# A change to a kernel

A Trainium2 kernel in Tile. Each change is traced through the code before it is run; then its result is given, and at the end why.

## The inputs

From the reference program:

~~~python
D_MODEL = 1024
BATCH = 1
SEQ = 512
DEPTH = 2
HEAD_DIM = 64
A_HEADS = 4
A_KV_HEADS = 2
B_HEADS = 6
C_HEADS = 6
D_MIX = (A_HEADS + B_HEADS + C_HEADS) * HEAD_DIM
D_FF = 2816
GRID_W = 64
ROPE_THETA = 10000.0
Q_BLOCK = 128
DIL_PAIRS = ((128, 1), (512, 4), (2048, 16))
REL_BUCKETS = 32
REL_MAX_DIST = 1024
CONV_K = 5
CHUNK = 64
NORM_EPS = 1e-6
NEG_INF = -1e30
A_QW = A_HEADS * HEAD_DIM
A_KVW = A_KV_HEADS * HEAD_DIM
B_W = B_HEADS * HEAD_DIM
C_W = C_HEADS * HEAD_DIM
IN_SIZES = (A_QW, A_KVW, A_KVW, B_W, B_W, B_W, C_W, C_W, C_W, C_W, 2 * C_HEADS, 2 * C_HEADS)
N_IN = sum(IN_SIZES)
IN_SPLITS = [int(s) for s in np.cumsum(IN_SIZES)[:-1]]
kernel_name = 'hymba_style_hybrid_encoder'
F32 = jnp.float32
_drawn_inputs = setup_inputs
def setup_inputs(seed: int = 0) -> dict:
    key = jax.random.key(seed)
    ks = iter(jax.random.split(key, 40))
    L = DEPTH
    def nrm(shape, scale):
        return jax.random.normal(next(ks), shape, F32) * scale
    def gain(shape):
        return 1.0 + 0.02 * jax.random.normal(next(ks), shape, F32)
    x = nrm((BATCH, SEQ, D_MODEL), 1.0)
    rel_bias = nrm((REL_BUCKETS, B_HEADS), 0.5)
    ffn1_norm = gain((L, D_MODEL))
    ffn1_w_gate = nrm((L, D_MODEL, D_FF), D_MODEL ** -0.5)
    ffn1_w_up = nrm((L, D_MODEL, D_FF), D_MODEL ** -0.5)
    ffn1_w_down = nrm((L, D_FF, D_MODEL), D_FF ** -0.5)
    mix_norm = gain((L, D_MODEL))
    w_in = nrm((L, D_MODEL, N_IN), D_MODEL ** -0.5)
    a_q_norm = gain((L, HEAD_DIM))
    a_k_norm = gain((L, HEAD_DIM))
    b_q_norm = gain((L, HEAD_DIM))
    b_k_norm = gain((L, HEAD_DIM))
    c_conv = nrm((L, CONV_K, 3 * C_W), CONV_K ** -0.5)
    c_A_log = jnp.log(jax.random.uniform(next(ks), (L, 2, C_HEADS), F32, 1.0, 16.0))
    dt = jnp.exp(jax.random.uniform(next(ks), (L, 2, C_HEADS), F32, math.log(1e-3), math.log(1e-1)))
    c_dt_bias = dt + jnp.log(-jnp.expm1(-dt))
    c_out_norm = gain((L, HEAD_DIM))
    w_out = nrm((L, D_MIX, D_MODEL), D_MIX ** -0.5)
    ffn2_norm = gain((L, D_MODEL))
    ffn2_w_gate = nrm((L, D_MODEL, D_FF), D_MODEL ** -0.5)
    ffn2_w_up = nrm((L, D_MODEL, D_FF), D_MODEL ** -0.5)
    ffn2_w_down = nrm((L, D_FF, D_MODEL), D_FF ** -0.5)
    return {'x': x, 'rel_bias': rel_bias,
            'ffn1_norm': ffn1_norm, 'ffn1_w_gate': ffn1_w_gate, 'ffn1_w_up': ffn1_w_up, 'ffn1_w_down': ffn1_w_down,
            'mix_norm': mix_norm, 'w_in': w_in,
            'a_q_norm': a_q_norm, 'a_k_norm': a_k_norm, 'b_q_norm': b_q_norm, 'b_k_norm': b_k_norm,
            'c_conv': c_conv, 'c_A_log': c_A_log, 'c_dt_bias': c_dt_bias, 'c_out_norm': c_out_norm,
            'w_out': w_out,
            'ffn2_norm': ffn2_norm, 'ffn2_w_gate': ffn2_w_gate, 'ffn2_w_up': ffn2_w_up, 'ffn2_w_down': ffn2_w_down}
def setup_inputs(seed=0):
    import zlib
    import numpy as np
    out = dict(_drawn_inputs(seed))
    spreads = {}
    factors = {'ffn1_norm': 4.0,
     'mix_norm': 3.01,
     'a_q_norm': 8.0,
     'a_k_norm': 8.0,
     'b_q_norm': 8.0,
     'b_k_norm': 8.0,
     'c_out_norm': 5.896,
     'ffn2_norm': 5.136}
    for name, (base, spread) in spreads.items():
        noise = np.random.default_rng([zlib.crc32(name.encode()), seed]).standard_normal(out[name].shape)
        drawn = base * np.exp(spread * noise) if base else spread * noise
        out[name] = __import__('jax').numpy.asarray(drawn.astype(out[name].dtype))
    for name, factor in factors.items():
        out[name] = (out[name] * factor).astype(out[name].dtype)
    return out
~~~

## The kernel

This version passes the check below. Parts that the changes do not touch are left out, as marked.

~~~python
from contextlib import ExitStack, nullcontext
import math
import numpy as np
import concourse.bass as bass
import concourse.tile as tile
from concourse import mybir
F32 = mybir.dt.float32
F32R = mybir.dt.float32r
BF16 = mybir.dt.bfloat16
I32 = mybir.dt.int32
AF = mybir.ActivationFunctionType
ALU = mybir.AluOpType
AX = mybir.AxisListType.X
PSUM = bass.MemoryType.PSUM
DRAM = bass.MemoryType.DRAM
P = 128
T = 512
D = 1024
FF = 2816
KD = D // P
NT = T // P
NL = 2
# ... lines 23 to 30 stand in the diff
GATES, DECAYS = 5, 5
EPS = 1e-6
NEG = -1e30
NLINE = 2 * T - 1
NWIN = T + 3 * P
CONST_COLS = {}
_off = 0
# ... lines 38 to 57 left out
    same = (m // 64) == (j // 64)
# ... lines 59 to 96 left out
class Body:
# ... lines 98 to 111 left out
    def open_work(self):
        self.work = ExitStack()
        side = {"side": "right", "reuse_waits": "tile"}
# ... lines 115 to 120 left out
    def load_x(self):
        src = self.a["x"] if self.saved is None else self.saved
        self.x_scope = self.tc.tile_pool(name="x", bufs=KD, side="right", reuse_waits="tile")
# ... lines 124 to 151 left out
    def build_lines(self, ps=None):
        nc = self.nc
        self.line = self.dram.tile([6, P * (2 * T + 1)], F32, name="line")
        one = self.dram.tile([6, NLINE], F32, name="oneline")
        with self.tc.tile_pool(name="lines", bufs=1) as lp, (nullcontext(ps) if ps else self.banks("lp")) as ps:
# ... lines 157 to 164 left out
            row = lp.tile([6, NLINE], F32, name="row")
# ... lines 166 to 171 left out
        for h in range(6):
            dst = self.line[h:h + 1, :].rearrange("o (p n) -> (o p) n", n=2 * T + 1)[:, 0:NLINE]
            nc.scalar.dma_start(out=dst, in_=one[h:h + 1, :].to_broadcast([P, NLINE]))
    def weight(self, src, n, tiles=None):
        nc = self.nc
        if tiles is None:
            raw = self.wp.tile([P, n], F32, name="wraw", tag="wraw", bufs=2)
# ... lines 179 to 182 left out
        with self.tc.high_priority():
            nc.sync.dma_start(out=raw, in_=src)
            nc.scalar.activation(out=hi, in_=raw, func=AF.Copy)
            nc.vector.tensor_tensor(out=lo, in0=raw, in1=hi, op=ALU.subtract)
        return hi, lo
    def mm3(self, out, w, x, first, last):
        nc = self.nc
        nc.tensor.matmul(out=out, lhsT=w[0], rhs=x[0], start=first, stop=False)
        nc.tensor.matmul(out=out, lhsT=w[0], rhs=x[1], start=False, stop=False)
        nc.tensor.matmul(out=out, lhsT=w[1], rhs=x[0], start=False, stop=last)
    def rsqrt(self, y, v, t):
# ... lines 194 to 196 left out
        nc.vector.tensor_scalar(out=y.bitcast(I32), in0=t.bitcast(I32), scalar1=-1.0, scalar2=float(0x5F3759DF),
                                op0=ALU.mult, op1=ALU.add)
        for _ in range(3):
            nc.vector.tensor_tensor(out=t, in0=y, in1=y, op=ALU.mult)
            nc.vector.scalar_tensor_tensor(out=t, in0=t, scalar=-0.5, in1=v, op0=ALU.mult, op1=ALU.mult)
            nc.vector.scalar_tensor_tensor(out=y, in0=t, scalar=1.5, in1=y, op0=ALU.add, op1=ALU.mult)
    def norm_add(self, n, i):
# ... lines 204 to 207 left out
        n["hi"] = nc.scalar.activation(out=hi, in_=x, func=AF.Copy, scale=g)
        nc.vector.scalar_tensor_tensor(out=lo, in0=x, scalar=g, in1=hi, op0=ALU.mult, op1=ALU.subtract)
        n["x"].append((hi, lo))
        if i == 0:
            n["acc"] = self.npool.tile([P, T], F32, name="acc")
            nc.gpsimd.tensor_tensor(out=n["acc"], in0=x, in1=x, op=ALU.mult)
        else:
# ... lines 215 to 223 stand in the diff
                                 rhs=self.ones[:, 0:1], start=True, stop=True)
        v = self.npool.tile([P, NT], F32, name="nv")
        t = self.npool.tile([P, NT], F32, name="nt")
# ... lines 227 to 233 stand in the diff
        r = self.npool.tile([P, T], F32, name="rstd")
        nc.vector.tensor_copy(out=r, in_=pr)
        n["rstd"], n["rcol"] = r, col
    def banks(self, name):
        return self.tc.tile_pool(name=name, bufs=4, space=PSUM, reuse_waits="tile")
    def ffn(self, n, wgu, wd, nxt):
        nc, tc = self.nc, self.tc
        scope = lambda name, bufs: tc.tile_pool(name=name, bufs=bufs, reuse_waits="tile")
        with scope("fs", 2) as fs, scope("fh", max(FGROUPS)) as fh, self.banks("fp") as ps:
            f0 = 0
            for gi, ng in enumerate(FGROUPS):
                hs = []
                for f in range(f0, f0 + ng):
                    if self.hold and f == 3:
                        self.build_lines(ps)
                    pp = []
                    for which in range(2):
                        hold = self.tc.issue_after(self.hold) if self.hold and f + which == 1 else nullcontext()
                        with hold:
                            hi, lo = self.weight(wgu[f, :, which], D)
                        p = ps.tile([P, T], F32, name="pg", tag="mm")
                        pp.append(p)
                        for k in range(KD):
                            c = slice(k * P, k * P + P)
                            self.mm3(p, (hi[:, c], lo[:, c]), n["x"][k], k == 0, k == KD - 1)
                        if which == 0:
                            if f == 0:
                                self.norm_end(n, ps)
# ... lines 262 to 266 left out
                    nc.vector.tensor_tensor(out=h, in0=pp[1], in1=s, op=ALU.mult)
                    hh = fh.tile([P, T], F32R, name="hh")
                    hl = fh.tile([P, T], F32R, name="hl")
                    nc.scalar.activation(out=hh, in_=h, func=AF.Copy)
                    nc.vector.tensor_tensor(out=hl, in0=h, in1=hh, op=ALU.subtract)
                    hs.append((hh, hl))
                for dm in range(KD):
                    hi, lo = self.weight(wd[dm, :, f0 * P:(f0 + ng) * P], ng * P)
                    p = ps.tile([P, T], F32, name="pd", tag="mm")
                    for j in range(ng):
                        c = slice(j * P, j * P + P)
                        self.mm3(p, (hi[:, c], lo[:, c]), hs[j], j == 0, j == ng - 1)
                    nc.vector.scalar_tensor_tensor(out=self.x[dm], in0=p, scalar=0.5, in1=self.x[dm],
                                                   op0=ALU.mult, op1=ALU.add)
                    if gi == len(FGROUPS) - 1 and nxt is not None:
# ... lines 282 to 285 left out
    def mixer(self, n, l, sm, nxt):
        def scope(name, **kw):
            return self.tc.tile_pool(name=name, bufs=1, reuse_waits="tile", **kw)
        right = {"side": "right"}
        with scope("mix") as mp:
            m = Mixer(self, n, l, sm, mp)
            aux = scope("aux", space=PSUM)
            m.ps = aux.__enter__()
# ... lines 294 to 332 stand in the diff
                    self.open_work()
                    self.load_x()
                    with scope("outp", space=PSUM, **right) as pp:
                        m.project_out(pp, qkvp, nxt)
class Mixer:
# ... lines 338 to 344 stand in the diff
        hi, lo = w
        p = pp.tile([P, T], F32, name="pc", tag="mm", bufs=self.nmm)
        for kk in range(KD):
            c = slice(kk * rows, kk * rows + rows)
            self.k.mm3(p[0:rows], (hi[:, c], lo[:, c]), self.n["x"][kk], kk == 0, kk == KD - 1)
        return p
    def silu(self, pool, out, half, bufs=2):
        nc = self.nc
        t = pool.tile([P, T], F32, name="tanh", bufs=bufs)
        nc.scalar.activation(out=t, in_=half, func=AF.Tanh)
        nc.vector.scalar_tensor_tensor(out=out, in0=t, scalar=1.0, in1=half, op0=ALU.add, op1=ALU.mult)
    def conv(self, pp, pool, ct):
        k, nc, n = self.k, self.nc, self.n
        p = self.columns(pp, k.weight(k.a["w_c"][self.l, ct], D), P)
        xb = pool.tile([P, T + 4], F32, name="xb", bufs=2)
# ... lines 360 to 362 left out
        y = pool.tile([P, T], F32, name="cs", bufs=9)
        taps = self.sm["conv"] if ct < 6 else self.half
        w = lambda j: taps[:, ct * 5 + j:ct * 5 + j + 1]
        nc.scalar.activation(out=y, in_=xb[:, 0:T], func=AF.Copy, scale=w(0))
        for j in range(1, 5):
            nc.vector.scalar_tensor_tensor(out=y, in0=xb[:, j:j + T], scalar=w(j), in1=y, op0=ALU.mult, op1=ALU.add)
        if ct < 6:
            nc.scalar.activation(out=y, in_=y, func=AF.Silu)
        else:
            self.silu(pool, y, y)
        return y
# ... lines 374 to 380 stand in the diff
        nc.vector.tensor_tensor(out=ab, in0=p[0:24], in1=n["rstd"][0:24], op=ALU.mult)
        self.ab = ab
        pss = pp.tile([P, T], F32, name="pss")
        cs = []
        for ct in range(6):
            y = self.conv(pp, pool, ct)
            cs.append(y)
            sq = pool.tile([P, T], F32, name="sqc", bufs=2)
            nc.scalar.activation(out=sq, in_=y, func=AF.Square)
            for t in range(NT):
                for r in (0, 64):
                    nc.tensor.matmul(out=pss[r:r + 64, t * 12 + 2 * ct:t * 12 + 2 * ct + 2],
                                     lhsT=sq[:, t * P + r:t * P + r + 64], rhs=c["heads"], start=True, stop=True)
# ... lines 394 to 400 left out
        cs = [self.conv(pp, pool, ct) for ct in range(6, 9)]
        self.delta_values(cs)
    def project_z(self, pp, pool):
        k, nc, n = self.k, self.nc, self.n
        self.z = self.mp.tile([P, 3, T], F32, name="z")
        for j in range(3):
            p = self.columns(pp, k.weight(k.a["w_c"][self.l, 9 + j], D), P)
# ... lines 408 to 410 left out
    def delta_gates(self, pool):
        nc, mp, c, sm = self.nc, self.mp, self.c, self.sm
        ident = c["ident"]
        pt = self.aux("pabt")
# ... lines 415 to 422 left out
        sh = [P, m, 6]
        both = [P, 2, NT, 6]
# ... lines 425 to 466 left out
        self.step = mp.tile([P, 2, 8, 6], F32, name="step")
        self.lstep = mp.tile([P, 8, 2, 3], F32, name="lstep")
# ... lines 469 to 476 left out
    def delta_keys(self, pool, cs, pss):
        nc, mp, c, k = self.nc, self.mp, self.c, self.k
        self.kq = [mp.tile([P, 2, 8, 64], F32, name=f"kq{p}") for p in range(3)]
        ssq = pool.tile([P, NT, 12], F32, name="ssq")
        wide = pool.tile([P, NT, 32], F32, name="rq")
        nc.gpsimd.memset(wide, 0.0)
        rq = wide[:, :, 0:12]
        tmp = pool.tile([P, NT, 12], F32, name="rt")
        nc.vector.tensor_scalar(out=ssq, in0=pss[:, 0:48].rearrange("p (t h) -> p t h", h=12), scalar1=EPS, scalar2=None,
                                op0=ALU.add)
        k.rsqrt(rq, ssq, tmp)
        nc.vector.tensor_scalar(out=rq[:, :, 0:6], in0=rq[:, :, 0:6], scalar1=0.125, scalar2=None, op0=ALU.mult)
        rows = self.aux("prq")
        for t in range(NT):
            nc.tensor.transpose(out=rows[0:32, t * P:t * P + P], in_=wide[:, t], identity=c["ident"])
        both = pool.tile([64, T], F32R, name="rqr")
        nc.scalar.activation(out=both[0:32], in_=rows[0:32], func=AF.Copy)
        nc.vector.tensor_tensor(out=both[32:64], in0=rows[0:32], in1=both[0:32], op=ALU.subtract)
        chunks = lambda ap: ap.rearrange("p (c i) -> p c i", i=64)
        for a in range(2):
            for pr in range(3):
                ct = 3 * (1 - a) + pr
                p = self.aux("pR")
                nc.tensor.matmul(out=p, lhsT=k.pick[:, ct * P:ct * P + P], rhs=both, start=True, stop=True)
                nc.vector.tensor_tensor(out=self.kq[pr][:, a], in0=chunks(p), in1=chunks(cs[ct]), op=ALU.mult)
    def delta_updates(self, pool):
        nc, c = self.nc, self.c
        self.kd = [self.mp.tile([P, NT, 384], F32, name=f"kd{d}") for d in range(2)]
        hd = lambda ap: ap.rearrange("p (h d) -> p h d", d=64)
        for t in range(NT):
            p = self.aux("pt")
            for pr in range(3):
                nc.tensor.transpose(out=p[:, pr * P:pr * P + P], in_=self.kq[pr][:, 0, 2 * t:2 * t + 2].rearrange("p c i -> p (c i)"), identity=c["ident"])
            for d in range(2):
                tau = t if d == 0 else 3 - t
                nc.vector.tensor_tensor(out=hd(self.kd[d][:, t]), in0=hd(p[:, 0:384]),
                                        in1=self.ek[:, d, tau].unsqueeze(2).to_broadcast([P, 6, 64]), op=ALU.mult)
    def delta_values(self, cs):
        nc = self.nc
        self.vs = self.mp.tile([P, 8, 384], F32, name="vs")
        for t in range(NT):
            p = self.aux("pt")
            for pr in range(3):
                nc.tensor.transpose(out=p[:, pr * P:pr * P + P], in_=cs[pr][:, t * P:t * P + P], identity=self.c["ident"])
# ... lines 521 to 528 stand in the diff
        self.dec = []
        for t in range(NT):
            for d in range(2):
                sfx = "_f" if d == 0 else "_r"
                tau = t if d == 0 else 3 - t
                gt = dec.tile(sh, F32, name="gt", bufs=2)
                nc.gpsimd.tensor_tensor(out=gt, in0=self.g[:, d, tau].unsqueeze(2).to_broadcast(sh),
                                        in1=c["tri64" + sfx].unsqueeze(1).to_broadcast(sh), op=ALU.mult)
                pe = self.aux("pe")
# ... lines 538 to 540 left out
                nc.tensor.matmul(out=pv, lhsT=k.ident16, rhs=k.mask16[:, d].unsqueeze(1).to_broadcast(sh),
                                 start=False, stop=True)
                de = dec.tile(sh, F32, name="de", bufs=8)
                nc.scalar.activation(out=de, in_=pv, func=AF.Exp)
                db = dec.tile(sh, F32, name="db", bufs=8)
                nc.gpsimd.tensor_tensor(out=db, in0=de, in1=self.nbeta[:, d, tau].unsqueeze(2).to_broadcast(sh),
                                        op=ALU.mult)
                self.dec.append((de, db))
    def delta_systems(self):
        nc, mp = self.nc, self.mp
        self.Y = [mp.tile([P, NT, 6, 64], F32, name=f"Y{d}") for d in range(2)]
        self.A = [mp.tile([P, NT, 6, 64], F32, name=f"A{d}") for d in range(2)]
        for t in range(NT):
            for par in range(2):
                pgq = self.aux("pgq")
                hb = slice(64 * par, 64 * par + 64)
                for pr in range(3):
                    for hf in range(2):
                        kq = self.kq[pr]
                        nc.tensor.matmul(out=pgq[64 * hf:64 * hf + 64, pr * P:pr * P + P],
                                         lhsT=kq[hb, 0, 2 * t + hf], rhs=kq[hb, :, 2 * t + hf],
                                         start=True, stop=True)
                pv = pgq[:, 0:384].rearrange("p (h a i) -> p h a i", a=2, i=64)
                for d in range(2):
                    de, db = self.dec[2 * t + d]
                    nc.vector.tensor_tensor(out=self.Y[d][:, t, par::2], in0=pv[:, :, 0], in1=db[:, par::2], op=ALU.mult)
                    nc.vector.tensor_tensor(out=self.A[d][:, t, par::2], in0=pv[:, :, 1], in1=de[:, par::2], op=ALU.mult)
    def delta_solve(self, pool):
        nc, k = self.nc, self.k
        dma = nc.sync
        nb = NT * 6
        n96 = 4 * nb
        X = pool.tile([P, nb, 32], F32, name="X")
        block = lambda y, b: y[32 * b:32 * b + 32].rearrange("p t h i -> p (t h) i")[:, :, 32 * (b % 2):32 * (b % 2) + 32]
        fm = "b s j i -> (b s) j i"
# ... lines 576 to 590 stand in the diff
            shp = [n96, 2, na, nz]
# ... lines 592 to 610 stand in the diff
        parts = []
        for hf in range(2):
            for d in range(2):
                a, b = 64 * hf + 32 * d, 64 * hf + 32 * (1 - d)
                parts.append((self.Y[d], slice(a, a + 32), slice(b, b + 32), slice(32 * (1 - d), 32 * (1 - d) + 32)))
        turns = [(q, divmod(q, 6)) for q in range(12)]
        for tp in range(2):
            p1 = self.aux("pp1")
            for q, (t, h) in turns:
                t += 2 * tp
                for y, ra, rb, cols in parts:
                    nc.tensor.matmul(out=p1[rb, q * 32:q * 32 + 32], lhsT=y[ra, t, h, cols], rhs=X[ra, t * 6 + h],
                                     start=True, stop=True)
            ps = pool.tile([P, 384], F32, name="p1s")
            nc.scalar.activation(out=ps, in_=p1[:, 0:384], func=AF.Copy)
            p2 = self.aux("pp2")
            for q, (t, h) in turns:
                t += 2 * tp
                for y, ra, rb, cols in parts:
                    nc.tensor.matmul(out=p2[ra, q * 32:q * 32 + 32], lhsT=ps[rb, q * 32:q * 32 + 32],
                                     rhs=y[rb, t, h, cols], start=True, stop=True)
            for y, ra, rb, cols in parts:
                dst = y[ra, 2 * tp:2 * tp + 2].rearrange("p t h i -> p (t h) i")[:, :, cols]
                nc.scalar.activation(out=dst, in_=p2[ra, 0:384].rearrange("p (q i) -> p q i", i=32), func=AF.Copy)
    def delta_scan(self, sp):
# ... lines 636 to 645 stand in the diff
            for d in range(2):
# ... lines 647 to 665 stand in the diff
            for h in range(6):
                for d, ch, t, r in dirs:
                    nc.tensor.matmul(out=pr_[r, h * 64:h * 64 + 64], lhsT=self.Y[d][r, t, h],
                                     rhs=rhs[r, h * 64:h * 64 + 64], start=True, stop=True)
            vn = sp.tile([P, 384], F32, name="vn")
            nc.vector.tensor_tensor(out=hd(vn), in0=hd(pr_[:, 0:384]),
                                    in1=self.step[:, 0, s].unsqueeze(2).to_broadcast(sh), op=ALU.mult)
            if s < 7:
                pS = two("pS")
                for d, ch, t, r in dirs:
                    for h in range(6):
                        pr, par = divmod(h, 2)
# ... lines 678 to 690 stand in the diff
                    nc.tensor.matmul(out=po[r, h * 64:h * 64 + 64], lhsT=self.A[d][r, t, h],
                                     rhs=vn[r, h * 64:h * 64 + 64], start=True, stop=True)
            if s < 4:
                for d, ch, t, r in dirs:
                    if s == 0:
                        nc.scalar.activation(out=self.o[r, t], in_=po[r, 0:384], func=AF.Copy)
                    else:
                        nc.vector.tensor_tensor(out=self.o[r, t], in0=po[r, 0:384], in1=t2[r], op=ALU.add)
            else:
                nc.vector.tensor_tensor(out=t2, in0=po[:, 0:384], in1=t2, op=ALU.add)
                for d, ch, t, r in dirs:
                    nc.gpsimd.tensor_tensor(out=self.o[r, t], in0=self.o[r, t], in1=t2[r], op=ALU.add)
            yield
    def project_groups(self, pp_pool, mp, pool):
        k, nc, n, c = self.k, self.nc, self.n, self.c
        self.qkv = []
        gain = pool.tile([P, 384], F32, name="aqk")
        nc.scalar.dma_start(out=gain, in_=k.a["aqk"][self.l])
        self.ssq = mp.tile([P, 3, NT, 4], F32, name="ssqb")
# ... lines 710 to 718 stand in the diff
                    wc = slice(j * w, j * w + w)
                    xh, xl = n["x"][kk]
                    for t in range(NT):
                        tk = slice(t * P, t * P + P)
                        o = pp[t][:, 0:w]
                        nc.tensor.matmul(out=o, lhsT=xh[:, tk], rhs=hi[:, wc], start=kk == 0, stop=False)
                        nc.tensor.matmul(out=o, lhsT=xh[:, tk], rhs=lo[:, wc], start=False, stop=False)
# ... lines 726 to 743 stand in the diff
        nc.vector.tensor_scalar(out=self.nbk, in0=self.sm["bk"], scalar1=-1.0, scalar2=None, op0=ALU.mult)
    def scales(self, pool, name, ssq, shape):
        nc = self.nc
        rq, tmp = (pool.tile(shape, F32, name=f"r{x}{name}") for x in "qt")
# ... lines 748 to 759 stand in the diff
        for t in range(NT):
            qf = qkv[:, t, 0:384]
            q3 = qf.rearrange("p (h d) -> p h d", d=64)
            nc.vector.tensor_tensor(out=q3, in0=q3, in1=rq[:, t].unsqueeze(2).to_broadcast([P, 6, 64]), op=ALU.mult)
            nc.vector.tensor_tensor(out=qf, in0=qf, in1=gain, op=ALU.mult)
            cs = c["cos"][:, t * 64:t * 64 + 64].unsqueeze(1)
            sn = c["sin"][:, t * 64:t * 64 + 64].unsqueeze(1)
            rt = pool.tile([P, 6, 64], F32, name="rope")
            for hf in range(2):
                o = slice(32 * hf, 32 * hf + 32)
                i = slice(32 - 32 * hf, 64 - 32 * hf)
                nc.vector.tensor_tensor(out=rt[:, :, o], in0=q3[:, :, i], in1=sn[:, :, o].to_broadcast([P, 6, 32]),
                                        op=ALU.mult)
            nc.vector.tensor_tensor(out=q3, in0=q3, in1=cs.to_broadcast([P, 6, 64]), op=ALU.mult)
            nc.vector.tensor_tensor(out=q3, in0=q3, in1=rt, op=ALU.add)
    low, high = slice(0, 64), slice(64, 128)
    def open_keys(self, pool):
# ... lines 777 to 779 left out
        self.homes.append(pool)
        self.pads.append(kl)
    def turned(self, p, qkv, tl):
        for t in range(NT):
            self.nc.tensor.transpose(out=p[:, t * P:t * P + P], in_=qkv[:, t, tl * P:tl * P + P], identity=self.c["ident"])
        return p
    def queries(self, home, p, g):
        nc, low, high = self.nc, self.low, self.high
        gain = lambda r: g if isinstance(g, float) else g[r]
        out = []
        for hb, other in ((low, high), (high, low)):
            q = home.tile([P, T], F32R, name="qs", tag="qs", bufs=2)
            nc.scalar.activation(out=q[hb], in_=p[hb], func=AF.Copy, scale=gain(hb))
            nc.vector.scalar_tensor_tensor(out=q[other], in0=p[hb], scalar=gain(hb), in1=q[hb],
                                           op0=ALU.mult, op1=ALU.subtract)
            out.append(q)
        return out
    def keys(self, which, p, g):
        nc, low, high = self.nc, self.low, self.high
        gain = lambda r: g if isinstance(g, float) else g[r]
        kh, kl = self.homes[which].tile([P, 2, T], F32R, name="kh", tag="kh"), self.pads[which]
        for i, hb in enumerate((low, high)):
            for r in (low, high):
                nc.scalar.activation(out=kh[r, i], in_=p[hb], func=AF.Copy, scale=gain(r))
# ... lines 804 to 814 stand in the diff
        self.mix, self.exps = [None] * KD, []
        low, high = self.low, self.high
        ops = {0: self.first}
        def load(i):
            bank = lambda: pp.tile([P, T], F32, name="pqk", tag="t", bufs=2)
            home = self.homes[i % 2]
            if i == 1:
                ops[i] = (self.queries(home, self.turned(bank(), self.qkv[0], i), 0.125), *ops[0][1:])
            elif i < 5:
                g = self.qkv[i - 1]
                ops[i] = (self.queries(home, self.turned(bank(), g, 0), self.gq8),
                          self.keys((i - 1) % 2, self.turned(bank(), g, 1), self.nbk), g[:, :, 256:384])
        state = {}
        def scores(tile_, t):
            ps = [pp.tile([P, T], F32, name="psc", tag="s", bufs=2) for _ in range(2)]
            if t == 0:
                state["pv"] = pp.tile([P, T], F32, name="pav", tag="v")
                state["bias"] = []
                if tile_ >= 2:
                    for h in (2 * tile_ - 4, 2 * tile_ - 3):
                        bias = ap.tile([P, NWIN], F32, name="bias", bufs=BIAS_BUFS)
                        src = k.line[h:h + 1, 0:P * 2 * T].rearrange("o (p n) -> (o p) n", n=2 * T)
                        nc.sync.dma_start(out=bias, in_=src[:, P - 1:P - 1 + NWIN])
                        state["bias"].append(bias)
            if t == LOAD_AT:
                load(tile_ + 1)
            tk = slice(t * P, t * P + P)
            q, (kh, kl), v = ops[tile_]
            for par in range(2):
                nc.tensor.matmul(out=ps[par], lhsT=q[par][:, tk], rhs=kh[:, par], start=True, stop=False)
                nc.tensor.matmul(out=ps[par], lhsT=q[par][:, tk], rhs=kl[:, par], start=False, stop=True)
            probs = []
            for par in range(2):
                pb = ap.tile([P, T], F32, name="prob", bufs=2 * AHEAD + 2)
                row = ap.tile([P, 2], F32, name="row", bufs=2 * AHEAD + 2)
# ... lines 850 to 855 left out
                    nc.vector.tensor_tensor_reduce(out=pb, in0=ps[par], in1=state["bias"][par][:, o:o + T], scale=1.0,
                                                   scalar=3e38, op0=ALU.add, op1=ALU.min, accum_out=nm)
# ... lines 858 to 883 left out
        for unit in range(5 * NT):
# ... lines 885 to 890 left out
    def delta_finish(self, sp):
        k, nc, c = self.k, self.nc, self.c
        sh = [P, 6, 64]
        hd = lambda ap: ap.rearrange("p (h d) -> p h d", d=64)
        ssq = sp.tile([P, NT, 6], F32, name="ossq")
        rq = sp.tile([P, NT, 6], F32, name="orq")
        tmp = sp.tile([P, NT, 6], F32, name="ort")
        for ts in ((1, 3), (0, 4, 3)):
            ts = slice(*ts)
            for t in range(NT)[ts]:
                sq = sp.tile([P, 384], F32, name="t1")
# ... lines 902 to 909 left out
        for pr in range(3):
# ... lines 911 to 920 left out
    def project_out(self, pp, qkvp, nxt):
        k, nc = self.k, self.nc
        for dm in range(KD):
            spare = None
            if dm < 1:
                spare = (qkvp.tile([P, D], F32, name=f"woraw{dm}", tag="qkv1"),
# ... lines 927 to 990 left out
    for nm, src in (("ffn1", "ffn1_norm"), ("mix", "mix_norm"), ("ffn2", "ffn2_norm")):
        put(nm, z[src].reshape(NL, KD, P).transpose(0, 2, 1))
    put("conv", z["c_conv"].reshape(NL, 5, 9, P).transpose(0, 3, 2, 1).reshape(NL, P, 45))
    for nm, src in (("bq", "b_q_norm"), ("bk", "b_k_norm"), ("og", "c_out_norm")):
# ... lines 995 to 1015 left out
~~~

## The check

Each version is built for the chip and then run in the instruction-level simulator with its race detector on. The run must end, and the outputs must be finite and agree with the reference within bounds. A version can fail by a data race, a semaphore race, a deadlock, NaN or inf, wrong values, a read of memory that it has not written, or a refusal by the build. The simulator fills memory that was never written with NaN and refuses most reads of bytes that still belong to an earlier tile. Tile gives a tile its slot at its first write; tiles of one tag take their slots in the order in which the code first writes them, while other ready work may be reordered; a deadlock over slots is found when the kernel is built. The race detector takes semaphore waits and drains, with what follows from them, as order. Queue order serves between TensorE's matmuls and transposes, except in the row-tile case below; on another engine it does not order a compute instruction's write after an earlier compute instruction's read, whatever the distance. It also counts as data races, when nothing orders them, two engines on one PSUM bank and 32-partition quadrant, reads included; two matmuls from different row tiles of one tiling mode into one bank and quadrant; and two Pool instructions in which different Q7 cores both read or both write the same 16 partitions, the cores being counted from each operand's start partition. A wait on an engine's compute instruction covers its earlier compute instructions. Most reads of SBUF or PSUM bytes last written under another tensor's name are refused, padding included.

## Change 1, to the kernel above

~~~diff
--- before.py
+++ after.py
@@ -23,8 +23,8 @@
 FGROUPS = [8, 7, 7]
 AHEAD = 1
 HOLD = 5
-SCAN_AT = (2, 4, 5, 7, 8, 10, 11, 13)
-FINISH_AT = 14
+SCAN_AT = (1, 3, 4, 6, 7, 9, 10, 12)
+FINISH_AT = 13
 LOAD_AT = 2
 BIAS_BUFS = 4
 OUT_ORDER = [0, 1, 2, 3, 5, 6, 7, 4]
@@ -215,9 +215,9 @@
             sq = self.npool.tile([P, T], F32, name="sq", tag="sq", bufs=2)
             nc.scalar.activation(out=sq, in_=x, func=AF.Square)
             nc.gpsimd.tensor_tensor(out=n["acc"], in0=n["acc"], in1=sq, op=ALU.add)
-    def norm_end(self, n, ps):
-        nc = self.nc
-        pb = ps.tile([P, T], F32, name="pssq", tag="aux", bufs=3)
+    def norm_end(self, n, ps, nb=3):
+        nc = self.nc
+        pb = ps.tile([P, T], F32, name="pssq", tag="aux", bufs=nb)
         for t in range(NT):
             for r in (0, 64):
                 nc.tensor.matmul(out=pb[r:r + 64, t:t + 1], lhsT=n["acc"][:, t * P + r:t * P + r + 64],
@@ -227,7 +227,7 @@
         col = self.npool.tile([P, NT], F32, name="rcol")
         nc.vector.tensor_scalar(out=v, in0=pb[:, 0:NT], scalar1=1.0 / D, scalar2=EPS, op0=ALU.mult, op1=ALU.add)
         self.rsqrt(col, v, t)
-        pr = ps.tile([P, T], F32, name="prow", tag="aux", bufs=3)
+        pr = ps.tile([P, T], F32, name="prow", tag="aux", bufs=nb)
         for t in range(NT):
             nc.tensor.matmul(out=pr[:, t * P:t * P + P], lhsT=col[:, t:t + 1].to_broadcast([P, P]), rhs=self.c["ident"],
                              start=True, stop=True)
@@ -294,39 +294,44 @@
             with scope("conv") as pool:
                 with scope("mmc", space=PSUM, **right) as pp, scope("dec", **right) as dec:
                     m.project_c(pp, pool, dec)
+            aux.__exit__(None, None, None)
             with scope("qkv") as qkvp:
                 first = scope("first")
                 m.homes, m.pads = [], []
                 m.open_keys(first.__enter__())
                 solve = scope("solve")
                 pool = solve.__enter__()
+                aux = scope("join", space=PSUM)
+                m.ps, m.nb = aux.__enter__(), 3
                 m.delta_solve(pool)
-                m.nmm = 4
+                m.nmm = 5
                 with scope("mm", space=PSUM, **right) as pp, scope("gsc", **right) as gsc:
                     m.project_z(pp, gsc)
-                    with scope("pf", space=PSUM, **right) as pf:
-                        m.project_groups(pp, qkvp, gsc)
-                        m.first_pair(pf)
+                    m.project_groups(pp, qkvp, gsc)
                 self.close_work()
                 attn, attnp = scope("attn", **right), scope("attnp", space=PSUM, **right)
                 ap = attn.__enter__()
+                m.wide = lambda: ap.tile([P, NWIN], F32, name="bias", bufs=BIAS_BUFS)
+                m.solve_end()
                 m.open_keys(ap)
                 units = m.attention(ap, attnp.__enter__())
                 next(units)
                 with self.tc.issue_after(m.exps[-1].ins):
                     m.join_blocks(pool)
-                next(units)
+                m.square_group(0)
+                unit = next(units)
                 solve.__exit__(None, None, None)
                 aux.__exit__(None, None, None)
                 with scope("scanp", space=PSUM) as m.ps:
                     with scope("scan") as sp:
                         scan = m.delta_scan(sp)
-                        m.scale_groups(sp)
-                        for unit in units:
+                        while unit is not None:
                             for _ in range(SCAN_AT.count(unit)):
                                 next(scan)
+                            m.scale_step(sp, unit)
                             if unit == FINISH_AT:
                                 m.delta_finish(sp)
+                            unit = next(units, None)
                     attnp.__exit__(None, None, None)
                     attn.__exit__(None, None, None)
                     first.__exit__(None, None, None)
@@ -338,7 +343,7 @@
     def __init__(self, k, n, l, sm, mp):
         self.k, self.n, self.l, self.sm, self.mp = k, n, l, sm, mp
         self.tc, self.nc, self.c = k.tc, k.nc, k.c
-    nb, nmm = 3, 3
+    nb, nmm = 4, 3
     def aux(self, name):
         return self.ps.tile([P, T], F32, name=name, tag="aux", bufs=self.nb)
     def columns(self, pp, w, rows, last=None):
@@ -374,7 +379,7 @@
     def project_c(self, pp, pool, dec):
         k, nc, n, c = self.k, self.nc, self.n, self.c
         p = self.columns(pp, k.weight(k.a["w_ab"][self.l], KD * 24), 24)
-        k.norm_end(n, self.ps)
+        k.norm_end(n, self.ps, self.nb)
         self.half = pool.tile([P, 45], F32, name="half")
         nc.vector.tensor_scalar(out=self.half, in0=self.sm["conv"], scalar1=0.5, scalar2=None, op0=ALU.mult)
         ab = pool.tile([24, T], F32, name="ab")
@@ -521,8 +526,8 @@
             for hf in range(2):
                 r = slice(64 * hf, 64 * hf + 64)
                 a, b = sorted((2 * t + hf, 7 - 2 * t - hf))
-                nc.scalar.activation(out=self.vs[r, a:b + 1:b - a],
-                                     in_=p[r, 0:384].unsqueeze(1).to_broadcast([64, 2, 384]), func=AF.Copy)
+                self.last_v = nc.scalar.activation(out=self.vs[r, a:b + 1:b - a],
+                                                   in_=p[r, 0:384].unsqueeze(1).to_broadcast([64, 2, 384]), func=AF.Copy)
     def delta_decays(self, dec):
         nc, c, k = self.nc, self.c, self.k
         sh = [P, 6, 64]
@@ -576,15 +581,15 @@
         flip = "p j i -> p i j"
         scratch = [[k.dram.tile([4, nb, 32, 32], F32, name=f"s{i}_{self.l}_{d}") for i in range(3)] for d in range(2)]
         Z = pool.tile([n96, 2, 32, 32], F32, name="Z")
-        spare = self.homes[0]
-        turned = [spare.tile([n96, 32, 32], F32, name="zt0", tag="kh"), pool.tile([n96, 32, 32], F32, name="zt1")]
+        zt = pool.tile([n96, 32, 32], F32, name="zt", tag="zt")
         for d in (1, 0):
             s1 = scratch[d][0]
             for b in range(4):
                 dma.dma_start(out=s1[b].rearrange("s j i -> j s i"), in_=block(self.Y[d], b))
-            dma.dma_start(out=turned[1] if d else Z[:, 0], in_=s1.rearrange(fm))
-        nc.scalar.activation(out=Z[:, 1], in_=turned[1].rearrange(flip), func=AF.Copy)
-        tmp = spare.tile([n96, 2, 256], F32, name="ztmp", tag="qs", bufs=2)
+            dma.dma_start(out=zt if d else Z[:, 0], in_=s1.rearrange(fm))
+        with self.tc.issue_after(self.last_v.ins):
+            nc.scalar.activation(out=Z[:, 1], in_=zt.rearrange(flip), func=AF.Copy)
+        tmp = pool.tile([n96, 2, 256], F32, name="ztmp", tag="zt")
         for r in range(1, 31):
             na, nz = r, 31 - r
             tv = tmp[:, :, 0:na * nz].rearrange("p d (a b) -> p d a b", b=nz)
@@ -592,19 +597,36 @@
             dst = Z[:, :, 0:r, r + 1:32]
             nc.vector.tensor_tensor(out=tv, in0=Z[:, :, 0:r, r:r + 1].to_broadcast(shp),
                                     in1=Z[:, :, r:r + 1, r + 1:32].to_broadcast(shp), op=ALU.mult)
-            last = nc.vector.tensor_tensor(out=dst, in0=dst, in1=tv, op=ALU.add)
-        self.last = [last]
+            nc.vector.tensor_tensor(out=dst, in0=dst, in1=tv, op=ALU.add)
         nc.vector.memset(Z.rearrange("p d j i -> p d (j i)")[:, :, 0:1024:33], 1.0)
+        self.solved = X, Z, scratch, block, fm, flip
+    def solve_end(self):
+        nc = self.nc
+        dma = nc.sync
+        X, Z, scratch, block, fm, flip = self.solved
+        n96 = 4 * NT * 6
+        Yd = lambda d, b: dma.dma_start(out=block(self.Y[d], b), in_=scratch[d][1][b].rearrange("s j i -> j s i"))
+        Xd = lambda d, b: dma.dma_start(out=X[32 * b:32 * b + 32], in_=scratch[d][2][b].rearrange("s j i -> j s i"))
         for d in range(2):
-            nc.scalar.activation(out=turned[d], in_=Z[:, d].rearrange(flip), func=AF.Copy)
-            for z, sd in ((Z[:, d], scratch[d][1 + d]), (turned[d], scratch[d][2 - d])):
-                dma.dma_start(out=sd.rearrange(fm), in_=z)
-        for d in range(2):
-            _, s2, s3 = scratch[d]
-            for b in range(4):
-                dma.dma_start(out=block(self.Y[d], b), in_=s2[b].rearrange("s j i -> j s i"))
-                if b % 2 == d:
-                    dma.dma_start(out=X[32 * b:32 * b + 32], in_=s3[b].rearrange("s j i -> j s i"))
+            dma.dma_start(out=scratch[d][1 + d].rearrange(fm), in_=Z[:, d])
+        for hf in range(2):
+            for d in range(2):
+                half = slice(16 * hf, 16 * hf + 16)
+                zt = self.wide()[0:n96, 0:512].rearrange("p (i j) -> p i j", j=32)
+                src = Z[:, d].rearrange(flip)[:, half]
+                if d == 0:
+                    nc.scalar.activation(out=zt, in_=src, func=AF.Copy)
+                else:
+                    nc.gpsimd.tensor_copy(out=zt, in_=src)
+                dma.dma_start(out=scratch[d][2 - d].rearrange(fm)[:, half], in_=zt)
+        for b in range(4):
+            Yd(0, b)
+        for b in (1, 3):
+            Xd(1, b)
+        for b in range(4):
+            Yd(1, b)
+        for b in (0, 2):
+            Xd(0, b)
         self.X = X
     def join_blocks(self, pool):
         nc, X = self.nc, self.X
@@ -636,10 +658,11 @@
         nc = self.nc
         self.nb = 1
         self.o = sp.tile([P, NT, 384], F32, name="otok")
-        S = sp.tile([P, 2, 3, P], F32, name="S")
-        nc.gpsimd.memset(S, 0.0)
+        S = sp.tile([P, 2, 3, 64], F32, name="S")
         sh = [P, 6, 64]
         hd = lambda ap: ap.rearrange("p (h d) -> p h d", d=64)
+        hv = lambda ap: ap.rearrange("p e (h d) -> p e h d", d=64)
+        eo = lambda ap: ap.rearrange("p (h e d) -> p e h d", e=2, d=64)
         two = lambda name: self.ps.tile([P, 2, T], F32, name=name, tag="two")
         for s in range(8):
             dirs = []
@@ -647,19 +670,21 @@
                 ch = s if d == 0 else 7 - s
                 t, hf = divmod(ch, 2)
                 dirs.append((d, ch, t, slice(64 * hf, 64 * hf + 64)))
-            es = self.step[:, 1, s].unsqueeze(2).to_broadcast(sh)
+            es = self.step[:, 1, s].rearrange("p (h e) -> p e h", e=2).unsqueeze(3).to_broadcast([P, 2, 3, 64])
             if s > 0:
                 pkq = two("pkq")
                 for i in range(2):
-                    for d, ch, t, r in dirs:
-                        for pr in range(3):
-                            nc.tensor.matmul(out=pkq[r, i, pr * P:pr * P + P], lhsT=self.kq[pr][:, i, ch], rhs=S[:, d, pr],
-                                             start=True, stop=True)
+                    for h in range(6):
+                        for d, ch, t, r in dirs:
+                            pr, q = h // 2, slice(64 * (h % 2), 64 * (h % 2) + 64)
+                            nc.tensor.matmul(out=pkq[r, h % 2, (3 * i + pr) * 64:(3 * i + pr) * 64 + 64], lhsT=self.kq[pr][q, i, ch],
+                                             rhs=S[q, d, pr], start=True, stop=True)
                 rhs = sp.tile([P, 384], F32, name="t1")
-                nc.vector.tensor_tensor(out=hd(rhs), in0=hd(pkq[:, 0, 0:384]), in1=es, op=ALU.mult)
-                nc.vector.tensor_tensor(out=rhs, in0=self.vs[:, s], in1=rhs, op=ALU.subtract)
+                nc.vector.tensor_tensor(out=eo(rhs), in0=hv(pkq[:, :, 0:192]), in1=es, op=ALU.mult)
+                made = nc.vector.tensor_tensor(out=rhs, in0=self.vs[:, s], in1=rhs, op=ALU.subtract)
                 t2 = sp.tile([P, 384], F32, name="t2")
-                nc.vector.tensor_tensor(out=hd(t2), in0=hd(pkq[:, 1, 0:384]), in1=es, op=ALU.mult)
+                with self.tc.issue_after(made.ins):
+                    nc.vector.tensor_tensor(out=eo(t2), in0=hv(pkq[:, :, 192:384]), in1=es, op=ALU.mult)
             else:
                 rhs = self.vs[:, 0]
             pr_ = self.aux("prr")
@@ -678,13 +703,13 @@
                         nc.tensor.matmul(out=pS[64 * par:64 * par + 64, d, pr * 64:pr * 64 + 64],
                                          lhsT=self.kd[d][r, t, h * 64:h * 64 + 64], rhs=vn[r, h * 64:h * 64 + 64],
                                          start=True, stop=True)
-                for par in range(2):
-                    q = slice(64 * par, 64 * par + 64)
-                    ns = S[q, :, :, 64 * par:64 * par + 64]
-                    nc.gpsimd.tensor_tensor(out=ns, in0=ns, in1=self.lstep[q, s].unsqueeze(3).to_broadcast([64, 2, 3, 64]),
+                new = pS[:, :, 0:192].rearrange("p d (h v) -> p d h v", v=64)
+                if s == 0:
+                    nc.vector.tensor_copy(out=S, in_=new)
+                else:
+                    nc.gpsimd.tensor_tensor(out=S, in0=S, in1=self.lstep[:, s].unsqueeze(3).to_broadcast([P, 2, 3, 64]),
                                             op=ALU.mult)
-                    nc.vector.tensor_tensor(out=ns, in0=pS[q, :, 0:192].rearrange("p d (h v) -> p d h v", v=64), in1=ns,
-                                            op=ALU.add)
+                    nc.vector.tensor_tensor(out=S, in0=new, in1=S, op=ALU.add)
             po = self.aux("po")
             for h in range(6):
                 for d, ch, t, r in dirs:
@@ -710,9 +735,11 @@
         ssq = self.ssq
         for gi in range(4):
             nh, w = (6, 512) if gi == 0 else (4, 384)
-            pp = [pp_pool.tile([P, T], F32, name="pgr", tag="mm", bufs=4) for _ in range(NT)]
+            pp = [pp_pool.tile([P, T], F32, name="pgr", tag="mm", bufs=self.nmm) for _ in range(NT)]
             src = k.a["w_ga"][self.l] if gi == 0 else k.a["w_gb"][self.l, gi - 1]
             for ku in range(4):
+                if gi == 3 and ku == 2:
+                    self.first_pair()
                 hi, lo = k.weight(src[ku], 2 * w)
                 for j in range(2):
                     kk = 2 * ku + j
@@ -726,18 +753,20 @@
                         nc.tensor.matmul(out=o, lhsT=xl[:, tk], rhs=hi[:, wc], start=False, stop=kk == KD - 1)
             qkv = mp.tile([P, NT, w], F32, name=f"qkv{gi}")
             for t in range(NT):
-                nc.scalar.activation(out=qkv[:, t], in_=pp[t][:, 0:w], func=AF.Copy, scale=n["rcol"][:, t:t + 1])
+                if gi == 3 and t % 2:
+                    nc.vector.tensor_scalar(out=qkv[:, t], in0=pp[t][:, 0:w], scalar1=n["rcol"][:, t:t + 1], scalar2=None,
+                                            op0=ALU.mult)
+                else:
+                    nc.scalar.activation(out=qkv[:, t], in_=pp[t][:, 0:w], func=AF.Copy, scale=n["rcol"][:, t:t + 1])
             self.qkv.append(qkv)
-            wq = nh * 64
-            sums = pool.tile([P, NT, 6], F32, name="ssqa") if gi == 0 else ssq[:, gi - 1]
-            with self.tc.issue_after(self.last[0].ins) if gi else nullcontext():
+            if gi == 0:
+                sums = pool.tile([P, NT, 6], F32, name="ssqa")
                 for t in range(NT):
                     sq = pool.tile([P, 384], F32, name="sqg")
-                    nc.scalar.activation(out=sq[:, 0:wq], in_=qkv[:, t, 0:wq], func=AF.Square)
-                    nc.vector.tensor_reduce(out=sums[:, t], in_=sq[:, 0:wq].rearrange("p (h d) -> p h d", d=64), axis=AX,
-                                            op=ALU.add)
-            if gi == 0:
-                self.rotate(qkv, self.scales(pool, "a", sums, [P, NT, 6]), gain, pool)
+                    nc.scalar.activation(out=sq, in_=qkv[:, t, 0:384], func=AF.Square)
+                    nc.vector.tensor_reduce(out=sums[:, t], in_=sq.rearrange("p (h d) -> p h d", d=64), axis=AX, op=ALU.add)
+                with self.tc.high_priority():
+                    self.rotate(qkv, self.scales(pool, "a", sums, [P, NT, 6]), gain, pool)
         self.gq8 = self.mp.tile([P, 1], F32, name="gq8")
         nc.vector.tensor_scalar(out=self.gq8, in0=self.sm["bq"], scalar1=0.125, scalar2=None, op0=ALU.mult)
         self.nbk = self.mp.tile([P, 1], F32, name="nbk")
@@ -748,12 +777,24 @@
         nc.vector.tensor_scalar(out=ssq, in0=ssq, scalar1=1.0 / 64, scalar2=EPS, op0=ALU.mult, op1=ALU.add)
         self.k.rsqrt(rq, ssq, tmp)
         return rq
-    def scale_groups(self, pool):
-        rq = self.scales(pool, "b", self.ssq, [P, 3, NT, 4])
-        for g in range(3):
-            for t in range(NT):
+    def square_group(self, g):
+        nc = self.nc
+        for t in (0, 2):
+            sq = self.wide()[:, 0:512]
+            nc.scalar.activation(out=sq.rearrange("p (t c) -> p t c", c=256), in_=self.qkv[1 + g][:, t:t + 2, 0:256],
+                                 func=AF.Square)
+            nc.vector.tensor_reduce(out=self.ssq[:, g, t:t + 2].rearrange("p t h -> p (t h)"),
+                                    in_=sq.rearrange("p (h d) -> p h d", d=64), axis=AX, op=ALU.add)
+    def scale_step(self, pool, unit):
+        if unit in (1, 2):
+            self.square_group(unit)
+        if unit == 2:
+            self.rq = self.scales(pool, "b", self.ssq, [P, 3, NT, 4])
+        g, t = divmod(2 * unit - 6, 4) if unit < 5 else (1 + (unit - 5) // 4, (unit - 5) % 4)
+        for t in ((t, t + 1) if unit < 5 else (t,)):
+            if unit > 2 and g < 3:
                 q3 = self.qkv[1 + g][:, t, 0:256].rearrange("p (h d) -> p h d", d=64)
-                self.nc.gpsimd.tensor_tensor(out=q3, in0=q3, in1=rq[:, g, t].unsqueeze(2).to_broadcast([P, 4, 64]),
+                self.nc.gpsimd.tensor_tensor(out=q3, in0=q3, in1=self.rq[:, g, t].unsqueeze(2).to_broadcast([P, 4, 64]),
                                              op=ALU.mult)
     def rotate(self, qkv, rq, gain, pool):
         nc, c = self.nc, self.c
@@ -804,11 +845,11 @@
             nc.vector.scalar_tensor_tensor(out=kl[hb, i], in0=p[hb], scalar=gain(hb), in1=kh[hb, i],
                                            op0=ALU.mult, op1=ALU.subtract)
         return kh, kl
-    def first_pair(self, pool):
-        bank = lambda: pool.tile([P, T], F32, name="pfirst")
+    def first_pair(self):
         qkv = self.qkv[0]
-        kv = self.keys(0, self.turned(bank(), qkv, 2), 1.0), qkv[:, :, 384:512]
-        self.first = (self.queries(self.homes[0], self.turned(bank(), qkv, 0), 0.125), *kv)
+        with self.tc.high_priority():
+            kv = self.keys(0, self.turned(self.aux("pfirst"), qkv, 2), 1.0), qkv[:, :, 384:512]
+            self.first = (self.queries(self.homes[0], self.turned(self.aux("pfirst"), qkv, 0), 0.125), *kv)
     def attention(self, ap, pp):
         k, nc, c = self.k, self.nc, self.c
         ident = c["ident"]
~~~

### Trace

1. Hunks in order.
- `SCAN_AT` and `FINISH_AT` move one unit earlier.
- `norm_end` takes `nb` for PSUM tag `aux`.
- `mixer`: `aux` closes after `project_c`; new PSUM pool `join` (`nb` 3); `nmm` 5; pool `pf` goes; `wide` takes tag `bias` of `attn`; new loop with `scale_step`.
- Class default `nb` 4, passed to `norm_end`.
- `last_v` is recorded.
- `delta_solve`: `zt` and `ztmp` share tag `zt` in `solve`; the tail becomes `solve_end`; `self.last` goes.
- `delta_scan`: `S` is `[P,2,3,64]` with no memset; new `pkq` layout; new `S` update.
- `project_groups`: `first_pair` inside the loop; two evacuations on VectorE; squares only for `gi == 0`.
- `square_group` and `scale_step` replace `scale_groups`.
- `first_pair` uses `aux` tiles.

2. Do the PSUM banks fit in 8? During `project_c`: `aux` 4 + `mm` 3 + `pss` 1 = 8. During projection: `join` 3 + `mm` 5 = 8; `columns` and `pgr` both pass `self.nmm`, so the tag has one `bufs`. During attention: `join` 3 + `t` 2 + `s` 2 + `v` 1 = 8. The scan holds `two` 2 + `aux` 1 = 3 beside those 5. The rest of `attention` and `project_out` is left out. Each printed phase fits.

3. SBUF. Tag `zt` is max(4096, 2048) = 4096 bytes, equal to the old `zt1`. `S` falls from 3072 to 1536 bytes. `wide()` repeats the name, shape and `bufs` of the existing `bias` tag. Nothing grows.

4. Can tag `zt`, with one slot, lock? `zt` is written by the `d = 1` DMA and read once by the activation into `Z[:, 1]`. `tmp` is first written at `r = 1` by an instruction that reads `Z[:, :]` and so already follows that activation. `last_v` is a ScalarE instruction of the earlier `delta_values`, so the added edge points backward and forms no cycle.

5. `solve_end` against the old tail. `Z[:, d]` still goes to `scratch[d][1 + d]` and the flipped copy to `scratch[d][2 - d]`. For `hf = 0, d = 0`: rows 0:16 of the flip, `[96,16,32]`, go to `scratch[0][2]` rows 0:16. For `hf = 1, d = 1`: rows 16:32 go to `scratch[1][1]`. Both halves of both targets are filled before `Yd` and `Xd` read them. `Yd` reads index 1; `Xd` reads index 2 for `(1,1), (1,3), (0,0), (0,2)`, which is the old `b % 2 == d`. Each DMA reads `[0:96, 0:512]`, exactly the bytes written under that `bias` tile. The GpSimd copy is SBUF to SBUF, with both operands starting at partition 0, so the same core meets the same 16 partitions in both copies.

6. Slots of `bias` (4). `solve_end` takes four, each freed by its DMA. `square_group(0)`, `(1)` and `(2)` take two each, freed by the reduce. The real bias tiles begin at `tile_ = 2`, later in code order. No holder waits on a later tile of the tag.

7. `square_group`. The activation writes 2 × 256 = 512 columns; the reduce reads 8 × 64 = 512 and writes `ssq[:, g, t:t+2]`, 8 contiguous values. With `t = 0, 2` and `g = 0, 1, 2`, all of `ssq` is written before `scales` at unit 2. The squares read unscaled `qkv`, since scaling needs `unit > 2`.

8. `scale_step` by hand. Unit 1: `divmod(-4,4) = (-1,0)`, blocked by `unit > 2`. Unit 3: `(0,0)`, t = 0, 1. Unit 4: `(0,2)`, t = 2, 3. Units 5 to 8: g = 1, t = 0..3. Units 9 to 12: g = 2. Unit 13 on: g = 3, skipped. Every block is scaled once, and `self.rq` exists from unit 2.
Is a group scaled before `load` transposes it? `load(2)` reads `qkv[1]` at score index 4·1 + 2 = 6, `load(3)` at 10, `load(4)` at 14. The unit loop's body is left out. These fall in units 6, 10 and 14, each two units after the scaling ends at 4, 8 and 12. The margin is sufficient on that count.

9. Scan pacing. The old loop dropped two yields and began at 2; the new one keeps the second, unit 1, which heads `SCAN_AT`. Eight entries drive eight steps, the last at 12, and `delta_finish` follows at 13.

10. New `pkq` matmuls. At `s = 1`: `d = 0` has ch 1, r = 64:128; `d = 1` has ch 6, r = 0:64. At `s = 4`: ch 4 and 3. At `s = 7`: ch 7 and 0. The parities always differ, so both halves are written. `h = 0` uses rows q = 0:64 into bank 0; `h = 1` uses rows 64:128 into bank 1. The Trainium skill's page "PSUM — Partial Sum Buffer" states that different row tiles may not write one bank at once. Here the bank index `h % 2` also selects `q`, so each bank sees one row tile. Columns `(3*i + pr)*64` cover 0:384 in both banks, and the reads take 0:192 and 192:384.

11. The shared slot. `pS` takes tag `two` after `pkq`, and its bank `d` uses row tile `r`, which may differ from `q`. `pS` gets the slot only after the VectorE readers of `pkq`, which waited on those matmuls. The next `pkq` reads `S`, which VectorE wrote from `pS`. Both hand-overs pass through a semaphore.

12. Head order. `eo(rhs)` puts head `2h + e` at `[e, h]`; `hv` gives bank `e`, pair `h`; `es` splits `(h e)` alike. This equals the old column `pr*128 + par*64`. Each operand has three free dims and only `in0` lies in PSUM.

13. Who writes `S` without the memset? At `s = 0`, `tensor_copy(out=S, in_=new)` writes it whole. `new` is fully written: par 0, 1 × d 0, 1 × pr 0..2. The first read is at `s = 1`. The old value was 0·`lstep` + new, the same number. Later steps multiply on GpSimd from partition 0 and add on VectorE; the old code read both halves of `lstep`, so the same bytes are read.

14. `first_pair` at `gi = 3, ku = 2`. It reads `qkv[0]`, rotated at `gi = 0`, with constant gains, so `gq8` and `nbk` are not yet needed. Its two `aux` tiles are in `join`, apart from the four open `pgr` banks, so no accumulation bits are cleared. Tags `kh` and `qs` no longer carry solve scratch, so the slots are free. For `gi = 3`, ScalarE reads `pp[0]` and `pp[2]`, VectorE reads `pp[1]` and `pp[3]`: separate banks.

15. Removed items. The one printed reader of `self.last` is removed with it; that edge gave ordering only, and the data dependencies remain with Tile.

16. Weighing. No fault follows from the printed lines. The riskiest new access is the 64-row `pkq` matmul, closed by `pkq[r, h % 2, ...]` tying the bank to `q`. Next is the scaling schedule of step 8, which rests partly on omitted lines. The version is expected to pass.

Verdict before the run: it passes the check (chance of passing: 82 in 100).

### Result

The version passed the check.

## Why change 1 passed

A near version failed with a data race:

~~~text
PsumBankConflict: PSUM bank conflict (core 0): PE WRITE(pkq_4741) and the earlier PE WRITE(pkq_4741) both use PSUM bank 1, partitions 64-95, and nothing orders them: the earlier instruction is PE instruction #2766 and engine PE is only synchronized with PE instructions through #2745. PSUM collision: two Tensor Engine matmuls from different row tiles (stationary operands at SBUF partitions 0 and 64, tiling mode 64x64) write the same PSUM bank quadrant (partitions 64-127 and 64-127) without ordering. The PE array runs different row tiles of one tiling mode concurrently; on trn2 this is NRT error 1004 (PSUM_COLLISION) at 4 or more fp32 columns per matmul and silently wrong sums at 1-2 columns.
[cut]
~~~

From that version to this one:

~~~diff
--- before.py
+++ after.py
@@ -662,4 +662,6 @@
         sh = [P, 6, 64]
         hd = lambda ap: ap.rearrange("p (h d) -> p h d", d=64)
+        hv = lambda ap: ap.rearrange("p e (h d) -> p e h d", d=64)
+        eo = lambda ap: ap.rearrange("p (h e d) -> p e h d", e=2, d=64)
         two = lambda name: self.ps.tile([P, 2, T], F32, name=name, tag="two")
         for s in range(8):
@@ -669,5 +671,5 @@
                 t, hf = divmod(ch, 2)
                 dirs.append((d, ch, t, slice(64 * hf, 64 * hf + 64)))
-            es = self.step[:, 1, s].unsqueeze(2).to_broadcast(sh)
+            es = self.step[:, 1, s].rearrange("p (h e) -> p e h", e=2).unsqueeze(3).to_broadcast([P, 2, 3, 64])
             if s > 0:
                 pkq = two("pkq")
@@ -676,12 +678,12 @@
                         for d, ch, t, r in dirs:
                             pr, q = h // 2, slice(64 * (h % 2), 64 * (h % 2) + 64)
-                            nc.tensor.matmul(out=pkq[r, i, h * 64:h * 64 + 64], lhsT=self.kq[pr][q, i, ch],
+                            nc.tensor.matmul(out=pkq[r, h % 2, (3 * i + pr) * 64:(3 * i + pr) * 64 + 64], lhsT=self.kq[pr][q, i, ch],
                                              rhs=S[q, d, pr], start=True, stop=True)
                 rhs = sp.tile([P, 384], F32, name="t1")
-                nc.vector.tensor_tensor(out=hd(rhs), in0=hd(pkq[:, 0, 0:384]), in1=es, op=ALU.mult)
+                nc.vector.tensor_tensor(out=eo(rhs), in0=hv(pkq[:, :, 0:192]), in1=es, op=ALU.mult)
                 made = nc.vector.tensor_tensor(out=rhs, in0=self.vs[:, s], in1=rhs, op=ALU.subtract)
                 t2 = sp.tile([P, 384], F32, name="t2")
                 with self.tc.issue_after(made.ins):
-                    nc.vector.tensor_tensor(out=hd(t2), in0=hd(pkq[:, 1, 0:384]), in1=es, op=ALU.mult)
+                    nc.vector.tensor_tensor(out=eo(t2), in0=hv(pkq[:, :, 192:384]), in1=es, op=ALU.mult)
             else:
                 rhs = self.vs[:, 0]
~~~

The riskiest place is the `pkq` matmul in `delta_scan`. The old code contracted over all 128 partitions (`lhsT=self.kq[pr][:, i, ch]`), so there was one row tile. The change contracts over `q`, 64 rows starting at partition 0 for even `h` and 64 for odd `h`: two row tiles.

The rule comes from the check's text and from the Trainium skill's page "PSUM — Partial Sum Buffer": matmuls from different row tiles of one tiling mode may not write one bank and quadrant unordered, even in disjoint columns.

The near version wrote `out=pkq[r, i, h * 64:h * 64 + 64]`. There `i` chose the bank, so all six heads of one `i` shared it. `h = 0` and `h = 1` of one direction hit the same partitions `r` from different row tiles. The message matches: both writes are to `pkq_4741`, with stationary operands at partitions 0 and 64 and outputs on 64-127. The pair is likely adjacent heads of `d = 0` at `s = 1`, where `r` is 64:128.

The passing line writes `pkq[r, h % 2, (3 * i + pr) * 64:...]`. The same `h % 2` picks `q` and the bank, so each bank sees one row tile. `eo`, `hv` and the regrouped `es` restore head `2h + e`. Neither version was run on a chip.

The trace in hindsight. The forecast was right. Step 10 decided it: it tied the bank index `h % 2` to `q`, the line whose absence broke the near version. Step 12 confirmed the head order.

Step 8 rested on the left-out unit loop: units 6, 10 and 14 were inferred. Step 9 assumed that the second yield is 1. Step 2 could not see the rest of `attention`, and step 13 relied on the left-out writes of `lstep`. The pass settles these for the check: the scaling precedes each `load`, the banks fit, and the values agree.

To carry over. When a change splits a 128-row contraction into 64-row halves, list for each PSUM bank and quadrant the start partitions of the `lhsT` operands that write it. Unordered writes from two row tiles of one tiling mode to the same 32-partition quadrant need separate banks; separate columns are not enough.
